# A change to a kernel

A Trainium2 kernel in Tile for eight cores. Each change is traced through the code before it is run; then its result is given, and at the end why.

## The inputs

From the reference program:

~~~python
D_MODEL = 1024
BATCH = 1
SEQ = 2048
DEPTH = 1
N_META = 16
GRID_W = 64
HEAD_DIM = 128
N_Q_HEADS = 4
N_KV_HEADS = 2
Q_GROUP = N_Q_HEADS // N_KV_HEADS
ATTN_W = N_Q_HEADS * HEAD_DIM
KV_W = N_KV_HEADS * HEAD_DIM
N_FOURIER_GROUPS = 4
FOURIER_GROUP_W = 128
FOURIER_W = N_FOURIER_GROUPS * FOURIER_GROUP_W
MIX_W = ATTN_W + FOURIER_W
IN_PROJ_W = ATTN_W + 2 * KV_W + FOURIER_W
D_FF = 4 * D_MODEL
Q_BLOCK = 128
ROPE_THETA = 10000.0
ROPE_AXIS_DIM = HEAD_DIM // 2
RMS_EPS = 1e-6
kernel_name = 'hymba_axial_gqa_fnet_encoder_block'
_drawn_inputs = setup_float32
def setup_float32(seed: int = 0) -> dict:
    key = jax.random.key(0)
    ks = jax.random.split(key, 16)
    f32 = jnp.float32
    def gain(k, shape):
        return 1.0 + 0.02 * jax.random.normal(k, shape, f32)
    x = jax.random.normal(ks[0], (BATCH, SEQ, D_MODEL), f32)
    meta_tokens = jax.random.normal(ks[1], (N_META, D_MODEL), f32)
    g_mix = gain(ks[2], (DEPTH, D_MODEL))
    w_in = jax.random.normal(ks[3], (DEPTH, D_MODEL, IN_PROJ_W), f32) * D_MODEL ** -0.5
    g_q = gain(ks[4], (DEPTH, HEAD_DIM))
    g_k = gain(ks[5], (DEPTH, HEAD_DIM))
    w_fourier = jax.random.normal(ks[6], (DEPTH, N_FOURIER_GROUPS, FOURIER_GROUP_W, FOURIER_GROUP_W), f32) * FOURIER_GROUP_W ** -0.5
    g_attn_out = gain(ks[7], (DEPTH, ATTN_W))
    g_fourier_out = gain(ks[8], (DEPTH, FOURIER_W))
    w_out = jax.random.normal(ks[9], (DEPTH, MIX_W, D_MODEL), f32) * MIX_W ** -0.5
    g_mlp = gain(ks[10], (DEPTH, D_MODEL))
    w_up = jax.random.normal(ks[11], (DEPTH, D_MODEL, D_FF), f32) * D_MODEL ** -0.5
    w_down = jax.random.normal(ks[12], (DEPTH, D_FF, D_MODEL), f32) * D_FF ** -0.5
    g_final = gain(ks[13], (D_MODEL,))
    return {'x': x, 'meta_tokens': meta_tokens, 'g_mix': g_mix, 'w_in': w_in, 'g_q': g_q, 'g_k': g_k,
            'w_fourier': w_fourier, 'g_attn_out': g_attn_out, 'g_fourier_out': g_fourier_out, 'w_out': w_out,
            'g_mlp': g_mlp, 'w_up': w_up, 'w_down': w_down, 'g_final': g_final}
def setup_float32(seed=0):
    import zlib
    import numpy as np
    out = dict(_drawn_inputs(seed))
    spreads = {}
    factors = {'g_q': 5.227,
     'g_k': 4.577,
     'g_attn_out': 5.432,
     'g_fourier_out': 5.578,
     'g_mlp': 3.862,
     'g_final': 2.742}
    for name, (base, spread) in spreads.items():
        noise = np.random.default_rng([zlib.crc32(name.encode()), seed]).standard_normal(out[name].shape)
        drawn = base * np.exp(spread * noise) if base else spread * noise
        out[name] = __import__('jax').numpy.asarray(drawn.astype(out[name].dtype))
    for name, factor in factors.items():
        out[name] = (out[name] * factor).astype(out[name].dtype)
    return out
def setup_inputs():
    return {k: jnp.asarray(v).astype(jnp.bfloat16) for k, v in setup_float32(0).items()}
~~~

## The kernel

This version passes the check below.

~~~python
import math
import numpy as np
import concourse.bass as bass
from concourse import mybir
from concourse.replica_groups import CoreAddress, get_dma_mask_from_physical, logical_to_physical_core_id
BF = mybir.dt.bfloat16
F16 = mybir.dt.float16
F32 = mybir.dt.float32
AF = mybir.ActivationFunctionType
OP = mybir.AluOpType
AX = mybir.AxisListType
L = 2064
NM = 16
TOK = 256
EPS = 1e-6
KB = 1024
def input_shard_spec():
    return {
        "x": (None, ("core_a", "core_b", "hbm"), None),
        "w_fourier": (None, ("core_a", "core_b"), None, None),
    }
def _route(src, dst):
    s_, d_ = logical_to_physical_core_id(src), logical_to_physical_core_id(dst)
    a = CoreAddress.from_physical(d_)
    return (a.rid, a.pnc), get_dma_mask_from_physical(s_, d_)
def _rope_tables():
    inv = 10000.0 ** (-np.arange(0, 64, 2, dtype=np.float64) / 64)
    def tab(row, col):
        ar = inv[:, None] * row[None, :]
        ac = inv[:, None] * col[None, :]
        ang = np.concatenate([ar, ar, ac, ac], 0)
        return np.cos(ang), np.sin(ang)
    mc, ms = tab(np.full((NM,), -1.0), np.arange(NM, dtype=np.float64))
    real = np.zeros((8, 128, 2, TOK), np.float16)
    for c in range(8):
        t = np.arange(TOK) + c * TOK
        cc, ss = tab((t // 64).astype(np.float64), (t % 64).astype(np.float64))
        real[c, :, 0], real[c, :, 1] = cc, ss
    meta = np.stack([mc, ms], 1).astype(np.float16)
    return real, meta
def _dft_tables():
    main = np.zeros((2, 128, 2, 2, 4, 264))
    left = np.zeros((2, 5, 2, 2, 264))
    l = np.arange(517)
    wt = np.ones(517)
    wt[0] = wt[516] = 0.5
    for h in range(2):
        for par in range(2):
            k = 512 * h + 2 * np.arange(264) + par
            ang = 2 * np.pi * ((l[:, None] * k[None, :]) % L) / L
            for a, f in ((0, np.cos), (1, np.sin)):
                m = f(ang) * wt[:, None]
                main[h, :, a, par] = m[:512].reshape(4, 128, 264).transpose(1, 0, 2)
                left[h, :, a, par] = m[512:]
    return main.astype(np.float16).reshape(2, 128, 4224), left.astype(np.float16).reshape(2, 5, 1056)
def _small_consts():
    n = np.arange(128)
    ident = np.eye(128)
    R = np.zeros((128, 128))
    for d in range(128):
        if (d % 64) < 32:
            R[d + 32, d] = -1.0
        else:
            R[d - 32, d] = 1.0
    ang = 2 * np.pi * np.outer(n, n) / 128
    s = 1.0 / math.sqrt(128.0)
    return np.concatenate([ident, R, np.cos(ang) * s, np.sin(ang) * s], 1).astype(np.float16)
def kernel(tc, ins, outs):
    nc = tc.nc
    E = mybir.EngineType
    with tc.manual_schedule(engines={E.PE, E.SP, E.Pool}):
        _body(tc, nc, ins, outs)
def _body(tc, nc, ins, outs):
    real_tab, meta_tab = _rope_tables()
    d_rope = nc.inline_tensor(real_tab.reshape(8, 128, 2 * TOK), name="rope_real")
    cst_np = np.concatenate([_small_consts(), meta_tab.reshape(128, 32)], 1)
    d_cst = nc.inline_tensor(np.ascontiguousarray(cst_np), name="small_cst")
    dft_main, dft_left = _dft_tables()
    d_dft = nc.inline_tensor(dft_main, name="dft_main")
    d_dfl = nc.inline_tensor(dft_left, name="dft_left")
    def after(inst, dep):
        tc.add_manual_dep(
            inst.ins, dep.ins.name,
            mybir.DependencyInfo(mybir.DependencyClass.Sync, mybir.DependencyReason.DATA),
            reason="paced load")
    x_d = ins["x"][0]
    w_in = ins["w_in"][0].rearrange("(k p) c -> p k c", p=128)
    w_up = ins["w_up"][0].rearrange("(k p) f -> p k f", p=128)
    w_dn = ins["w_down"][0].rearrange("(c t p) d -> c p t d", p=128, t=4)
    w_o = ins["w_out"][0].rearrange("(k p) d -> p k d", p=128)
    out_d = outs[0][0].rearrange("(r b p) d -> b p r d", b=2, p=128)
    GR = [list(range(8))]
    SC = 1.0 / math.sqrt(128.0)
    with tc.sbuf_pool(name="main", bufs=1) as pool, \
            tc.psum_pool(name="ps", bufs=1) as psp, \
            nc.allow_low_precision(reason="fp16/bf16 operands with fp32 accumulation"):
        def T(off, shape, dt, name):
            return pool.tile(shape, dt, name=name, tag=name, offset=int(off))
        def P(bank, shape, dt, name, off=0):
            return psp.tile(shape, dt, name=name, tag=name, offset=int(bank * 2048 + off))
        wup = [T(i * 8 * KB, [128, 8, 512], BF, f"wup{i}") for i in range(8)]
        wkv = T(64 * KB, [128, 8, 512], BF, "wkv")
        wu = T(72 * KB, [128, 8, 512], BF, "wu")
        wq = T(80 * KB, [128, 8, 512], BF, "wq")
        dft = T(88 * KB, [128, 2, 2, 4, 264], F16, "dft")
        dfl = T(88 * KB + 8448, [5, 2, 2, 264], F16, "dfl")
        fe = T(99 * KB, [128, 1034], F16, "fe")
        fo = T(99 * KB + 2080, [128, 1034], F16, "fo")
        kva = [T(107 * KB + b * 8256, [128, 8, 516], F16, f"kva{b}") for b in range(2)]
        usend = T(123.5 * KB, [128, 8, 256], F16, "usend")
        um = T(127.5 * KB, [128, 16], F16, "um")
        B2 = 144 * KB
        ulr = T(B2, [128, 2048], F16, "ulr")
        tt = T(B2 + 4160, [128, 2, 2, 4, 128], F16, "tt")
        ttl = T(B2 + 8256, [5, 2, 2, 128], F16, "ttl")
        xT = T(B2 + 9280, [128, 8, 272], F16, "xT")
        B3 = 160 * KB
        xfq = [T(B3 + b * 4128, [128, 4, 257], F32, f"xf{b}") for b in range(2)]
        xb = T(B3 + 8256, [128, 2, 1024], BF, "xb")
        B3b = B3 + 8256 + 4096
        kvm = [T(B3b + b * 1056, [128, 516], F16, f"kvm{b}") for b in range(2)]
        QT = T(B3b + 2112, [128, 4, 256], F16, "QT")
        B4 = B3b + 2112 + 2048
        ysend = T(B4, [128, 8, 256], F16, "ysend")
        yall = T(B4 + 4 * KB, [128, 8, 256], F16, "yall")
        PT = [T(B4 + 8 * KB + i * 2 * KB, [128, 2, 512], BF, f"PT{i}") for i in range(4)]
        aT = T(B4 + 16 * KB, [128, 4, 256], F16, "aT")
        yT = T(B4 + 18 * KB, [128, 4, 256], F16, "yT")
        B5 = B4 + 20 * KB
        cst = T(B5, [128, 544], F16, "cst")
        tabs = T(B5 + 1088, [128, 2, 272], F16, "tabs")
        idb = T(B5 + 2176, [128, 128], BF, "idb")
        onb = T(B5 + 2432, [128, 128], BF, "onb")
        gst = T(B5 + 2688, [16, 128], BF, "gst")
        gT = T(B5 + 2944, [128, 26], F32, "gT")
        wf = T(B5 + 3072, [128, 128], BF, "wf")
        AB = T(B5 + 3328, [128, 2, 128], F16, "AB")
        gfin = T(B5 + 3840, [128, 1024], BF, "gfin")
        kmeta = T(B5 + 5888, [128, 2, 16], F16, "kmeta")
        gsq = T(B5 + 5952, [128, 2], BF, "gsq")
        sm = T(B5 + 5984, [128, 64], F32, "sm")
        vmeta = T(B5 + 6240, [16, 2, 130], F16, "vmeta")
        xm = T(B5 + 6784, [16, 1024], BF, "xm")
        oall = T(B5 + 8832, [128, 4, 2, 128], F16, "oall")
        ob_ = [oall[:, :, b, :] for b in range(2)]
        jk = T(123.5 * KB, [128, 512], BF, "jk")
        gst1 = T(B5 + 11008, [8, 128], BF, "gst1")
        gqk = T(B5 + 11264, [2, 128], BF, "gqk")
        flg = T(B5 + 10880, [128, 16], F32, "flg")
        flgb = T(B5 + 10944, [128, 1], BF, "flgb")
        flgi = T(B5 + 10976, [1, 1], mybir.dt.int32, "flgi")
        B6 = 128 * KB
        junk = T(B6 + 7 * KB + 512, [128, 1024], BF, "junk")
        hn = T(B6 + 2 * KB, [128, 2, 1024], F16, "hn")
        hnm = T(B6 + 6 * KB, [16, 1024], F16, "hnm")
        ident = cst[:, 0:128]
        Rm = cst[:, 128:256]
        Cc = cst[:, 256:384]
        Sc = cst[:, 384:512]
        xv = x_d.rearrange("(b p) d -> p b d", p=128)
        nc.sync.dma_start(out=xb[:, 0], in_=xv[:, 0])
        nc.scalar.dma_start(out=xb[:, 1], in_=xv[:, 1])
        nc.gpsimd.dma_start(out=xm[:], in_=ins["meta_tokens"][:, :])
        nc.sync.dma_start(out=gst1[0:8, :], in_=ins["g_mix"][0].rearrange("(k p) -> k p", p=128))
        nc.sync.dma_start(out=cst[:, 0:128], in_=d_cst[:, 0:128])
        nc.sync.dma_start(out=wkv[:, :, 0:256], in_=w_in[:, :, 512:768])
        nc.gpsimd.dma_start(out=gqk[0:1, :], in_=ins["g_q"][:, :])
        nc.gpsimd.dma_start(out=gqk[1:2, :], in_=ins["g_k"][:, :])
        nc.sync.dma_start(out=wkv[:, :, 256:512], in_=w_in[:, :, 768:1024])
        nc.sync.dma_start(out=cst[:, 128:544], in_=d_cst[:, 128:544])
        pid = nc.sync.partition_id()
        nc.sync.dma_start(out=tabs[:, :, 0:256], in_=d_rope[bass.ds(pid, 1), :, :].rearrange("o p (a t) -> p (o a) t", a=2))
        for q in range(2):
            nc.sync.dma_start(out=wq[:, 4 * q:4 * q + 4, :], in_=w_in[:, 4 * q:4 * q + 4, 0:512])
        nc.gpsimd.dma_start(out=gst[0:4, :], in_=ins["g_attn_out"][0].rearrange("(k p) -> k p", p=128))
        nc.gpsimd.dma_start(out=gst[4:8, :], in_=ins["g_fourier_out"][0].rearrange("(k p) -> k p", p=128))
        nc.gpsimd.dma_start(out=gst[8:16, :], in_=ins["g_mlp"][0].rearrange("(k p) -> k p", p=128))
        for q in range(2):
            nc.sync.dma_start(out=wu[:, 4 * q:4 * q + 4, :], in_=w_in[:, 4 * q:4 * q + 4, 1024:1536])
        nc.sync.dma_start(out=wf[:], in_=ins["w_fourier"][0, 0])
        pid_v = nc.vector.partition_id()
        pid_t = nc.tensor.partition_id()
        nc.vector.memset(sm[:], 0.0)
        epsT = sm[:, 63:64]
        nc.vector.memset(epsT, EPS)
        nc.scalar.activation(sm[:, 62:63], epsT, AF.Abs_reciprocal_sqrt, bias=epsT, scale=1.0)
        warm = T(B6, [128, 512], BF, "warm")
        nc.vector.memset(onb[:], 1.0)
        nc.vector.memset(warm[:], 0.0)
        pw = P(5, [128, 512], F32, "pw")
        for _ in range(7):
            nc.tensor.matmul(pw[:], onb[:], warm[:], start=True, stop=True)
        for b in range(2):
            nc.vector.memset(kvm[b][:, 256:516].rearrange("p (a f) -> p a f", f=130)[:, :, 128:130], 1.0)
        nc.vector.memset(vmeta[:, :, 128:130], 1.0)
        nc.vector.tensor_copy(out=idb[:], in_=ident)
        def rstd(dst, ss, n, p=128):
            nc.scalar.activation(dst, ss, AF.Abs_reciprocal_sqrt, bias=epsT[0:p], scale=1.0 / n)
        for b in range(2):
            nc.scalar.activation(junk[:], xb[:, b, :], AF.Square, accum_out=sm[:, b:b + 1])
            rstd(sm[:, 4 + b:5 + b], sm[:, b:b + 1], 1024)
            nc.vector.tensor_scalar(out=hn[:, b, :], in0=xb[:, b, :], scalar1=sm[:, 4 + b:5 + b], scalar2=None, op0=OP.mult)
        pg = P(7, [128, 8], BF, "pg")
        nc.tensor.transpose(pg[:], gst1[:], idb[0:8, 0:8])
        nc.vector.tensor_copy(out=gT[:, 0:8], in_=pg[:])
        g_mix, g_q, g_k = gT[:, 0:8], gT[:, 8:9], gT[:, 9:10]
        g_at, g_fo, g_ml = gT[:, 10:14], gT[:, 14:18], gT[:, 18:26]
        nc.scalar.activation(junk[0:16], xm[:], AF.Square, accum_out=sm[0:16, 2:3])
        rstd(sm[0:16, 6:7], sm[0:16, 2:3], 1024, 16)
        nc.vector.tensor_scalar(out=hnm[:], in0=xm[:], scalar1=sm[0:16, 6:7], scalar2=None, op0=OP.mult)
        for b in range(2):
            px = P(b, [128, 8, 128], F16, f"px{b}")
            for k in range(8):
                nc.tensor.transpose(px[:, k, :], hn[:, b, k * 128:(k + 1) * 128], ident)
            for q in range(2):
                ks = slice(4 * q, 4 * q + 4)
                nc.vector.tensor_tensor(out=xT[:, ks, b * 128:128 + b * 128], in0=px[:, ks, :],
                                        in1=g_mix[:, ks].unsqueeze(2).to_broadcast([128, 4, 128]), op=OP.mult)
        pxm = P(6, [128, 8, 16], F16, "pxm")
        def meta_transpose():
            for k in range(8):
                nc.tensor.transpose(pxm[:, k, :], hnm[:, k * 128:(k + 1) * 128], ident[0:16, 0:16])
            nc.vector.tensor_tensor(out=xT[:, :, 256:272], in0=pxm[:],
                                    in1=g_mix.unsqueeze(2).to_broadcast([128, 8, 16]), op=OP.mult)
        nshift = sm[:, 10:11]
        def shift_of_gains():
            pgq = P(7, [128, 2], BF, "pgq")
            nc.tensor.transpose(pgq[:], gqk[:], idb[0:2, 0:2])
            nc.vector.tensor_copy(out=gT[:, 8:10], in_=pgq[:])
            nc.vector.tensor_tensor(out=gsq[:], in0=gT[:, 8:10], in1=gT[:, 8:10], op=OP.mult)
        def shift_of_gains2():
            pgs = P(7, [128, 2], F32, "pgs")
            nc.tensor.matmul(pgs[:], onb[:], gsq[:], start=True, stop=True)
            nc.vector.memset(sm[:, 11:12], 0.5)
            nc.vector.tensor_copy(out=sm[:, 8:10], in_=pgs[:])
            nc.vector.tensor_scalar(out=nshift, in0=sm[:, 8:9], scalar1=sm[:, 9:10], scalar2=1.0 / (128.0 * 128.0), op0=OP.mult, op1=OP.mult)
            nc.gpsimd.tensor_tensor(out=nshift, in0=nshift, in1=sm[:, 11:12], op=OP.pow)
            nc.vector.tensor_scalar(out=nshift, in0=nshift, scalar1=-4.0, scalar2=None, op0=OP.mult)
        rhs_ = {}
        rope_end = {}
        def queue_behind(inst, dep):
            tc.add_manual_dep(inst.ins, dep.ins.name,
                              mybir.DependencyInfo(mybir.DependencyClass.NoSync, mybir.DependencyReason.DATA),
                              reason="queue order")
        def st_(n):
            return 4 * n
        def rope_a(pp, n, g, idx, base):
            qg = T(base, [128, 2, n], F16, f"qg{idx}")
            sq = T(base + st_(n), [128, 2, n], BF, f"sq{idx}")
            nc.scalar.activation(sq[:], pp[:], AF.Square)
            nc.scalar.activation(qg[:], pp[:], AF.Copy, scale=g)
            return qg, sq, base
        def rope_b(st, n, tab, outs_, idx, pr, ps):
            qg, sq, base = st
            rh = T(base + 2 * st_(n), [128, 2, n], F16, f"rh{idx}")
            rhs_[idx] = rh
            t2 = T(base + 3 * st_(n), [128, 2, n], F16, f"t2{idx}")
            for j in range(2):
                nc.tensor.matmul(ps[:, j, :], onb[:], sq[:, j, :], start=True, stop=True)
            for j in range(2):
                nc.tensor.matmul(pr[:, j, :], Rm, qg[:, j, :], start=True, stop=True)
            nc.scalar.activation(rh[:], ps[:], AF.Abs_reciprocal_sqrt, bias=epsT, scale=1.0 / 128)
            cosb = tab[:, 0:1, :].to_broadcast([128, 2, n])
            sinb = tab[:, 1:2, :].to_broadcast([128, 2, n])
            nc.vector.tensor_tensor(out=t2[:], in0=pr[:], in1=sinb, op=OP.mult)
            nc.vector.tensor_tensor(out=qg[:], in0=qg[:], in1=cosb, op=OP.mult)
            nc.vector.tensor_tensor(out=qg[:], in0=qg[:], in1=t2[:], op=OP.add)
            for o_, sl in outs_:
                rope_end[idx] = nc.vector.tensor_tensor(out=o_, in0=qg[:, :, sl], in1=rh[:, :, sl], op=OP.mult)
        ka = {}
        def kproj(b):
            n = 128 + 16 * b
            pk = P(2 + b, [128, 2, n], F32, f"pk{b}")
            for j in range(2):
                for k in range(8):
                    nc.tensor.matmul(pk[:, j, :], wkv[:, k, j * 128:(j + 1) * 128], xT[:, k, b * 128:b * 128 + n],
                                     start=(k == 0), stop=(k == 7))
            ka[b] = rope_a(pk, n, g_k, b, B6 + 10 * KB + b * 2 * KB)
        def vproj(b):
            pv = P(4 + b, [128, 256], F32, f"pv{b}")
            for k in range(8):
                nc.tensor.matmul(pv[:], xT[:, k, b * 128:128 + b * 128], wkv[:, k, 256:512],
                                 start=(k == 0), stop=(k == 7))
            nc.scalar.activation(kvm[b][:, 256:516].rearrange("p (a f) -> p a f", f=130)[:, :, 0:128], pv[:].rearrange("p (j d) -> p j d", j=2), AF.Copy)
        def krope(b):
            kb_ = kvm[b][:, 0:256].rearrange("p (j t) -> p j t", j=2)
            if b == 0:
                kp = P(6, [128, 2, 2, 128], F32, "kp0")
                rope_b(ka[0], 128, tabs[:, :, 0:128], [(kb_, slice(0, 128))], 0, kp[:, 0], kp[:, 1])
            else:
                pr = P(7, [128, 2, 144], F32, "kpr1")
                ps = P(2, [128, 2, 144], F32, "kps1")
                rope_b(ka[1], 144, tabs[:, :, 128:272], [(kb_, slice(0, 128)), (kmeta[:], slice(128, 144))], 1, pr, ps)
        pu = [P(2 + q, [128, 2, 256], F32, f"pu{q}") for q in range(2)]
        us = usend[:].rearrange("p (g h) t -> p g h t", h=2)
        def uproj(g, ks=range(8)):
            for k in ks:
                nc.tensor.matmul(pu[g // 2][:, g % 2, :], wu[:, k, g * 128:(g + 1) * 128], xT[:, k, 0:256],
                                 start=(k == 0), stop=(k == 7))
        def u_out(q):
            gs = slice(2 * q, 2 * q + 2)
            queue_behind(nc.vector.tensor_copy(out=us[:, gs, 0, :], in_=pu[q][:]), rope_end[3])
            nc.vector.tensor_copy(out=us[:, gs, 1, :], in_=us[:, gs, 0, :])
        q_st = {}
        def qproj(q, between=None):
            pq = P(q, [128, 2, 256], F32, f"pq{q}")
            for j in range(2):
                h = 2 * q + j
                if j == 1 and between is not None:
                    between()
                for k in range(8):
                    nc.tensor.matmul(pq[:, j, :], wq[:, k, h * 128:(h + 1) * 128], xT[:, k, 0:256],
                                     start=(k == 0), stop=(k == 7))
            q_st[q] = rope_a(pq, 256, g_q, 2 + q, q * 4 * KB)
        def qrope(q):
            pr = P(4 + 2 * q, [128, 2, 256], F32, f"qpr{q}")
            ps = P(5 + 2 * q, [128, 2, 256], F32, f"qps{q}")
            rope_b(q_st[q], 256, tabs[:, :, 0:256], [(QT[:, 2 * q:2 * q + 2, :], slice(0, 256))], 2 + q, pr, ps)
        shift_of_gains()
        nc.vector.tensor_copy(out=tabs[:, :, 256:272], in_=cst[:, 512:544].rearrange("p (a t) -> p a t", a=2))
        kproj(0)
        meta_transpose()
        vproj(0)
        krope(0)
        kproj(1)
        shift_of_gains2()
        vproj(1)
        qproj(0, lambda: krope(1))
        qproj(1)
        pvm = P(3, [16, 256], F32, "pvm")
        for k in range(8):
            nc.tensor.matmul(pvm[:], xT[:, k, 256:272], wkv[:, k, 256:512], start=(k == 0), stop=(k == 7))
        nc.scalar.activation(vmeta[:, :, 0:128], pvm[:].rearrange("p (j d) -> p j d", j=2), AF.Copy)
        qrope(0)
        uproj(0)
        pg2 = P(7, [128, 16], BF, "pg2")
        nc.tensor.transpose(pg2[:], gst[:], idb[0:16, 0:16])
        nc.vector.tensor_copy(out=gT[:, 10:26], in_=pg2[:])
        uproj(1)
        qrope(1)
        u_out(0)
        pum = P(1, [128, 16], F32, "pum")
        for k in range(8):
            nc.tensor.matmul(pum[:], wu[:, k, bass.ds((pid_t // 2) * 128, 128)], xT[:, k, 256:272], start=(k == 0), stop=(k == 7))
        nc.scalar.activation(um[:], pum[:], AF.Copy)
        nc.scalar.activation(sm[:, 12:13], rhs_[3][:, 0, 0:1], AF.Exp)
        fd = T(80 * KB, [128, 2, 2, 520], F16, "fd")
        def folds():
            for dst, op in ((fe, OP.add), (fo, OP.subtract)):
                nc.vector.tensor_tensor(out=dst[:, 16:1033], in0=ulr[:, 0:1017], in1=ulr[:, 1016:2033][:, ::-1], op=op)
                nc.vector.tensor_tensor(out=dst[:, 1:16], in0=um[:, 1:16], in1=ulr[:, 2033:2048][:, ::-1], op=op)
                queue_behind(nc.vector.tensor_tensor(out=dst[:, 0:1], in0=um[:, 0:1], in1=um[:, 0:1], op=op), rope_end[3])
            for a, src in ((0, fe), (1, fo)):
                for par in range(2):
                    op = OP.add if (a + par) % 2 == 0 else OP.subtract
                    nc.vector.tensor_tensor(out=fd[:, a, par, 0:517], in0=src[:, 0:517], in1=src[:, 516:1033][:, ::-1], op=op)
        def f_ttl():
            ptl = P(6, [5, 2, 2, 128], F32, "ptl")
            for a in range(2):
                for par in range(2):
                    nc.tensor.matmul(ptl[:, a, par, :], fd[:, a, par, 512:517], AB[:, a, :], start=True, stop=True)
            nc.vector.tensor_copy(out=ttl[:], in_=ptl[:])
        def f_tt(a, par):
            pt_ = P(7 - par, [128, 4, 128], F32, f"pT{a}{par}")
            for lt in range(4):
                nc.tensor.matmul(pt_[:, lt, :], fd[:, a, par, lt * 128:(lt + 1) * 128], AB[:, a, :], start=True, stop=True)
            nc.vector.tensor_copy(out=tt[:, a, par], in_=pt_[:])
        ls = 1.0 / math.sqrt(float(L))
        P_ = T(72 * KB, [128, 2, 264], F32, "Psb")
        D_ = T(75 * KB, [128, 528], F16, "Dsb")
        M_ = T(77 * KB, [128, 528], F16, "Msb")
        yf = ysend[:].rearrange("p s t -> p (s t)")
        def f_pq(par, a):
            pp = P(7 - a, [128, 264], F32, f"pPQ{a}{par}")
            for lt in range(4):
                nc.tensor.matmul(pp[:], tt[:, a, par, lt, :], dft[:, a, par, lt, :], start=(lt == 0), stop=False)
            nc.tensor.matmul(pp[:], ttl[:, a, par, :], dfl[:, a, par, :], start=False, stop=True)
            if a == 0:
                nc.vector.tensor_scalar(out=P_[:, par, :], in0=pp[:], scalar1=ls, scalar2=None, op0=OP.mult)
            else:
                for dst, sg in ((D_, -ls), (M_, ls)):
                    nc.vector.scalar_tensor_tensor(out=dst[:].rearrange("p (i r) -> p r i", r=2)[:, par, :], in0=pp[:], scalar=sg,
                                                   in1=P_[:, par, :], op0=OP.mult, op1=OP.add)
        def f_send():
            nc.vector.tensor_copy(out=yf[:, 0:512], in_=D_[:, 16:528])
            nc.vector.tensor_copy(out=yf[:, 512:1024], in_=D_[:, 16:528])
            nc.vector.tensor_copy(out=yf[:, 1024:1536], in_=M_[:, 1:513][:, ::-1])
            nc.vector.tensor_copy(out=yf[:, 1536:2048], in_=yf[:, 1024:1536])
            with tc.collective(replica_groups=GR, shared_outs=[yall[:]], sems=1) as cc:
                (recv,) = cc.sems
                inc = cc.remote_dma_broadcast_einops(yall[:], ysend[:], remote_sem=recv, rearrange="R p S f -> S p R f")
                cc.wait_inc(recv, inc, acquire=[yall[:]])
        def k_tile(t, j):
            if t == 16:
                return kmeta[:, j, :]
            return kva[t // 8][:, t % 8, j * 128:(j + 1) * 128]
        def v_tile(t, j, n=129):
            if t == 16:
                return vmeta[:, j, 0:n]
            return kva[t // 8][:, t % 8, 256 + j * 130:256 + j * 130 + n]
        groups = [(2 * i, 2 * i + 1) for i in range(8)] + [(16,)]
        marks = {}
        accs = [None, None]
        def scores(b, gi):
            ps = P(6 if 9 * b + gi == 1 else 0 if 9 * b + gi == 0 else 2 * ((9 * b + gi + 1) % 2), [128, 2, 512], F32, f"s{b}_{gi}")
            pt = PT[(9 * b + gi) % 4]
            m = 16 if groups[gi][0] == 16 else 128
            for i, t in enumerate(groups[gi]):
                for j in range(2):
                    mm = nc.tensor.matmul(ps[0:m, i, j * 256:(j + 1) * 256].rearrange("p (h q) -> p h q", h=2),
                                          k_tile(t, j), QT[:, 2 * j:2 * j + 2, b * 128:(b + 1) * 128],
                                          start=True, stop=True)
            marks[(b, gi)] = mm
            n = len(groups[gi])
            nc.scalar.activation(pt[0:m, 0:n, :], ps[0:m, 0:n, :], AF.Exp, bias=nshift[0:m], scale=SC)
        def pvmm(b, gi):
            if gi == 0:
                accs[b] = P(4, [128, 4, 256], F32, f"acc{b}")
            pt = PT[(9 * b + gi) % 4]
            m = 16 if groups[gi][0] == 16 else 128
            for i, t in enumerate(groups[gi]):
                for h in range(4):
                    nc.tensor.matmul(accs[b][:, h, 0:129], pt[0:m, i, h * 128:(h + 1) * 128], v_tile(t, h // 2),
                                     start=(t == 0 and h % 2 == 0), stop=(t == 16), skip_group_check=True)
        def normalize(b):
            acc = accs[b]
            lsum = sm[:, 16 + 4 * b:20 + 4 * b]
            nc.vector.tensor_copy(out=lsum.unsqueeze(2), in_=acc[:, :, 128:129])
            if b == 1:
                okl = flg[:, 0:8]
                nc.vector.tensor_scalar(out=okl, in0=sm[:, 16:24], scalar1=1e-22, scalar2=None, op0=OP.is_ge)
                nc.vector.tensor_scalar(out=flg[:, 8:16], in0=sm[:, 16:24], scalar1=1e30, scalar2=None, op0=OP.is_le)
                nc.vector.tensor_tensor(out=okl, in0=okl, in1=flg[:, 8:16], op=OP.mult)
                nc.vector.tensor_reduce(out=flgb[:], in_=okl, axis=AX.X, op=OP.min)
            rl = sm[:, 24 + 4 * b:28 + 4 * b]
            nc.vector.reciprocal(out=rl, in_=lsum)
            nc.vector.tensor_tensor(out=ob_[b], in0=acc[:, :, 0:128],
                                    in1=rl.unsqueeze(2).to_broadcast([128, 4, 128]), op=OP.mult)
        def attn_post(b, bank, tag=""):
            nc.scalar.activation(jk[:].rearrange("p (h d) -> p h d", h=4), ob_[b], AF.Square, accum_out=sm[:, 32 + b:33 + b])
            pt_ = P(bank, [128, 4, 128], F16, f"pat{tag}{b}")
            for h in range(4):
                nc.tensor.transpose(pt_[:, h, :], ob_[b][:, h, :], ident)
            nc.vector.tensor_tensor(out=aT[:, :, b * 128:(b + 1) * 128], in0=pt_[:],
                                    in1=g_at.unsqueeze(2).to_broadcast([128, 4, 128]), op=OP.mult)
        wo = T(128 * KB, [128, 8, 1024], BF, "wo")
        pieces = []
        def bulk(dst, src):
            ld = nc.sync.dma_start(out=dst, in_=src)
            after(ld, pieces[-3] if len(pieces) >= 3 else marks[(0, 2)])
            pieces.append(ld)
        fill = {(0, 6): [f_ttl, lambda: f_tt(0, 0)], (0, 7): [lambda: f_tt(0, 1)], (0, 8): [lambda: f_tt(1, 0)]}
        with tc.collective(replica_groups=GR, shared_outs=[kva[0][:], kva[1][:]], sems=2) as cc:
            incs = [cc.remote_dma_broadcast_einops(kva[b][:], kvm[b][:], remote_sem=cc.sems[b], repeat="R p f -> S p R f")
                    for b in range(2)]
            for s_, i_, t_ in zip(cc.sems, incs, kva):
                cc.wait_inc(s_, i_, acquire=[t_[:]])
        uproj(2)
        pab = P(6, [128, 2, 128], F32, "pab")
        nc.tensor.matmul(pab[:, 0, :], Cc, wf[:], start=True, stop=True)
        nc.tensor.matmul(pab[:, 1, :], Sc, wf[:], start=True, stop=True)
        nc.scalar.activation(AB[:], pab[:, 0:2, :], AF.Copy)
        uproj(3, range(4))
        scores(0, 0)
        uproj(3, range(4, 8))
        u_out(1)
        scores(0, 1)
        with tc.collective(replica_groups=GR, shared_outs=[ulr[:]], sems=1) as cc:
            inc = cc.remote_dma_broadcast_einops(ulr[:].rearrange("p (r t) -> p r t", r=8), usend[:],
                                                 remote_sem=cc.sems[0], rearrange="R p S f -> S p R f")
            cc.wait_inc(cc.sems[0], inc, acquire=[ulr[:]])
        folds()
        for gi in range(2, 9):
            pvmm(0, gi - 2)
            scores(0, gi)
            for f in fill.get((0, gi), []):
                f()
        dft_src = d_dft[bass.ds(pid % 2, 1), :, :].rearrange("o p (a r t k) -> p (o a) r t k", a=2, r=2, t=4)
        for a in range(2):
            bulk(dft[:, a], dft_src[:, a])
        bulk(dfl[:], d_dfl[bass.ds(pid % 2, 1), :, :].rearrange("o p (a r k) -> p (o a) r k", a=2, r=2))
        for q in (2, 3, 0, 1):
            bulk(wo[:, 2 * q:2 * q + 2, :], w_o[:, 2 * q:2 * q + 2, :])
        for i in range(8):
            for q in range(2):
                bulk(wup[i][:, 4 * q:4 * q + 4, :], w_up[:, 4 * q:4 * q + 4, i * 512:(i + 1) * 512])
        nc.sync.dma_start(out=gfin[:], in_=ins["g_final"][:].unsqueeze(0).to_broadcast([128, 1024]))
        pvmm(0, 7)
        f_tt(1, 1)
        scores(1, 0)
        f_pq(0, 0)
        pvmm(0, 8)
        normalize(0)
        f_pq(0, 1)
        scores(1, 1)
        f_pq(1, 0)
        pvmm(1, 0)
        f_pq(1, 1)
        f_send()
        scores(1, 2)
        pvmm(1, 1)
        scores(1, 3)
        pvmm(1, 2)
        scores(1, 4)
        pvmm(1, 3)
        attn_post(0, 6)
        scores(1, 5)
        pvmm(1, 4)
        scores(1, 6)
        pvmm(1, 5)
        scores(1, 7)
        hsel = (pid_v + 2) // 4 % 2
        ysel = T(B4, [128, 4, 256], F16, "ysel")
        ysq = T(B4 + 2 * KB, [128, 4, 256], BF, "ysq")
        nc.vector.tensor_copy(out=ysel[:].unsqueeze(2),
                              in_=yall[:].rearrange("p (g h) t -> p g h t", h=2)[:, :, bass.ds(hsel, 1), :])
        nc.vector.tensor_tensor(out=ysq[:], in0=ysel[:], in1=ysel[:], op=OP.mult)
        nc.vector.tensor_tensor(out=yT[:], in0=ysel[:], in1=g_fo.unsqueeze(2).to_broadcast([128, 4, 256]), op=OP.mult)
        def half_proj(dst, src, k0, b, hf):
            for k in range(4):
                nc.tensor.matmul(dst, src[:, k, b * 128:(b + 1) * 128], wo[:, k0 + k, hf * 512:(hf + 1) * 512],
                                 start=(k == 0), stop=(k == 3))
        pfs = {}
        def fpart(b, hf):
            if hf == 0:
                pfs[b] = P(2 - 2 * b, [128, 2, 512], F32, f"pf{b}")
            half_proj(pfs[b][:, hf, :], yT, 4, b, hf)
        def fadd(b):
            if True:
                nc.vector.scalar_tensor_tensor(out=xfq[b][:, :, 0:256], in0=pfs[b][:].rearrange("p a (i c) -> p (a i) c", i=2), scalar=rf[:, b:b + 1],
                                               in1=xb[:, b, :].rearrange("p (q c) -> p q c", q=4), op0=OP.mult, op1=OP.add)
        pvmm(1, 6)
        scores(1, 8)
        pssf = P(7, [128, 2, 1], F32, "pssf")
        for b in range(2):
            for g in range(4):
                nc.tensor.matmul(pssf[:, b, :], ysq[:, g, b * 128:(b + 1) * 128], onb[:, 0:1], start=(g == 0), stop=(g == 3))
        rf = sm[:, 36:38]
        nc.vector.memset(sm[:, 60:62], -0.5)
        nc.vector.tensor_scalar(out=rf, in0=pssf[:].rearrange("p b o -> p (b o)"), scalar1=1.0 / 512, scalar2=EPS, op0=OP.mult, op1=OP.add)
        nc.gpsimd.tensor_tensor(out=rf, in0=rf, in1=sm[:, 60:62], op=OP.pow)
        pvmm(1, 7)
        fpart(0, 0)
        pvmm(1, 8)
        normalize(1)
        fpart(0, 1)
        fadd(0)
        fpart(1, 0)
        pfl = P(7, [1, 1], F32, "pfl")
        nc.tensor.matmul(pfl[:], flgb[:], onb[:, 0:1], start=True, stop=True)
        nc.vector.tensor_copy(out=flgi[:], in_=pfl[:])
        attn_post(1, 6)
        fpart(1, 1)
        flag = nc.values_load(flgi[0:1, 0:1], min_val=0, max_val=128)
        def redo_with_max():
            pf_ = T(80 * KB, [128, 2064], BF, "fb_p")
            ptf = T(84.5 * KB, [128, 17, 128], BF, "fb_pt")
            qv = QT[:].rearrange("p h t -> p (h t)")
            ov = oall[:].rearrange("p h b d -> p (h b d)")
            with tc.For_i(0, 8) as i:
                j = i // 4
                sA = P(4, [128, 2048], F32, "fb_s")
                sav = P(2, [128, 160], F32, "fb_m")
                sB, av = sav[:, 0:16], sav[:, 16:145]
                q_ = qv[:, bass.ds(i * 128, 128)]
                for t in range(16):
                    nc.tensor.matmul(sA[:, t * 128:(t + 1) * 128], q_, kva[t // 8][:, t % 8, bass.ds(j * 128, 128)],
                                     start=True, stop=True)
                nc.tensor.matmul(sB, q_, kmeta[:].rearrange("p j t -> p (j t)")[:, bass.ds(j * 16, 16)], start=True, stop=True)
                nc.vector.tensor_reduce(out=sm[:, 50:51], in_=sA[:], axis=AX.X, op=OP.max)
                nc.vector.tensor_reduce(out=sm[:, 51:52], in_=sB, axis=AX.X, op=OP.max)
                nc.vector.tensor_tensor(out=sm[:, 52:53], in0=sm[:, 50:51], in1=sm[:, 51:52], op=OP.max)
                nc.vector.tensor_scalar(out=sm[:, 53:54], in0=sm[:, 52:53], scalar1=-SC, scalar2=None, op0=OP.mult)
                nc.scalar.activation(pf_[:, 0:2048], sA[:], AF.Exp, bias=sm[:, 53:54], scale=SC)
                nc.scalar.activation(pf_[:, 2048:2064], sB, AF.Exp, bias=sm[:, 53:54], scale=SC)
                for c in range(3):
                    n = 8 if c < 2 else 1
                    m = 128 if c < 2 else 16
                    pt_ = P(3, [128, 8, 128], BF, f"fb_t{c}")
                    for u in range(n):
                        t = 8 * c + u
                        nc.tensor.transpose(pt_[0:m, u, :], pf_[:, t * 128:t * 128 + m], idb[:])
                    nc.vector.tensor_copy(out=ptf[0:m, 8 * c:8 * c + n, :], in_=pt_[0:m, 0:n, :])
                for t in range(17):
                    if t == 16:
                        v_ = vmeta[:].rearrange("p j f -> p (j f)")[:, bass.ds(j * 130, 129)]
                    else:
                        v_ = kva[t // 8][:, t % 8, bass.ds(j * 130 + 256, 129)]
                    nc.tensor.matmul(av, ptf[0:(16 if t == 16 else 128), t, :], v_, start=(t == 0), stop=(t == 16))
                nc.vector.reciprocal(out=sm[:, 54:55], in_=av[:, 128:129])
                nc.vector.tensor_scalar(out=ov[:, bass.ds(i * 128, 128)], in0=av[:, 0:128], scalar1=sm[:, 54:55], scalar2=None, op0=OP.mult)
            for b in range(2):
                attn_post(b, 3, "fb")
        with tc.If(flag < 128):
            redo_with_max()
        fadd(1)
        mT = T(B3b, [128, 8, 256], BF, "mT")
        hb = [T(B4 + 8 * KB + 2 * KB * b, [128, 1024], BF, f"hb{b}") for b in range(2)]
        jk3 = T(B4 + 12 * KB, [128, 1024], BF, "jk3")
        ra = sm[:, 38:40]
        rstd(ra, sm[:, 32:34], 512)
        def apart(b, hf):
            pa = P((6 + hf) if b == 0 else (4 + hf), [128, 512], F32, f"pa{b}{hf}")
            half_proj(pa[:], aT, 0, b, hf)
            xh = xfq[b][:, 2 * hf:2 * hf + 2, 0:256]
            nc.vector.scalar_tensor_tensor(out=xh, in0=pa[:].rearrange("p (i c) -> p i c", i=2), scalar=ra[:, b:b + 1],
                                           in1=xh, op0=OP.mult, op1=OP.add)
            nc.scalar.activation(hb[b][:, hf * 512:(hf + 1) * 512].rearrange("p (i c) -> p i c", i=2), xh, AF.Copy)
        def mtrans(b, hf):
            pm = P(2 - 2 * b + hf, [128, 4, 128], BF, f"pm{b}{hf}")
            for k in range(4):
                kk = hf * 4 + k
                nc.tensor.transpose(pm[:, k, :], hb[b][:, kk * 128:(kk + 1) * 128], idb[:])
            nc.vector.tensor_tensor(out=mT[:, hf * 4:hf * 4 + 4, b * 128:(b + 1) * 128], in0=pm[:],
                                    in1=g_ml[:, hf * 4:hf * 4 + 4].unsqueeze(2).to_broadcast([128, 4, 128]), op=OP.mult)
        hT = T(B2, [128, 32, 256], BF, "hT")
        ups = {}
        UB = [6, 4, 0, 2]
        def up(f4, bs):
            if f4 not in ups:
                ups[f4] = P(UB[f4 % 4], [128, 4, 256], F32, f"up{f4}")
            pu_ = ups[f4]
            c = slice(bs[0] * 128, (bs[-1] + 1) * 128)
            for i in range(4):
                for k in range(8):
                    nc.tensor.matmul(pu_[:, i, c], wup[f4][:, k, i * 128:(i + 1) * 128], mT[:, k, c],
                                     start=(k == 0), stop=(k == 7), skip_group_check=True)
        def act2(f4):
            rr = T(B4 + (f4 % 2) * 2 * KB, [128, 4, 256], BF, f"rr{f4}")
            nc.scalar.activation(rr[:], ups[f4][:], AF.Relu)
            nc.vector.tensor_tensor(out=hT[:, 4 * f4:4 * f4 + 4, :], in0=rr[:], in1=rr[:], op=OP.mult)
        apart(0, 0)
        apart(0, 1)
        apart(1, 0)
        mtrans(0, 0)
        mtrans(0, 1)
        apart(1, 1)
        def r2_of(b):
            ss = sm[:, 40 + b:41 + b]
            nc.scalar.activation(jk3[:].rearrange("p (q c) -> p q c", q=4), xfq[b][:, :, 0:256], AF.Square, accum_out=ss)
            nc.vector.tensor_scalar(out=ss, in0=ss, scalar1=1.0 / 1024, scalar2=EPS, op0=OP.mult, op1=OP.add)
            nc.vector.reciprocal(out=sm[:, 42 + b:43 + b], in_=ss)
            nc.vector.tensor_copy(out=xfq[b][:, :, 256:257], in_=sm[:, 42 + b:43 + b].unsqueeze(1).to_broadcast([128, 4, 1]))
        up(0, [0])
        mtrans(1, 0)
        mtrans(1, 1)
        up(1, [0])
        up(0, [1])
        act2(0)
        up(1, [1])
        act2(1)
        for b in range(2):
            r2_of(b)
        wdn = [T(64 * KB + i * 8 * KB, [128, 4, 1024], BF, f"wdn{i}") for i in range(8)]
        for i in range(8):
            for q in range(2):
                bulk(wdn[i][:, 2 * q:2 * q + 2, :], w_dn[i][:, 2 * q:2 * q + 2, :])
        CH = [(0, 1), (128, 2), (192, 4), (224, 4)]
        g_f = ins["g_final"]
        gfs, xs, msum, gall = {1: gfin}, [], {}, []
        mm_off = {2: 6 * KB, 4: 6 * KB + 512}
        for c in (2, 4):
            m_ = T(B4 + mm_off[c], [128, c, 128 // c], F32, f"msum{c}")
            if c == 2:
                a0, a1 = ident[:, 0:64], ident[:, 64:128]
            else:
                a0, a1 = msum[2][:, 0, 0:32], msum[2][:, 0, 32:64]
            n = 128 // c
            nc.vector.tensor_tensor(out=m_[:], in0=a0.unsqueeze(1).to_broadcast([128, c, n]),
                                    in1=a1.unsqueeze(1).to_broadcast([128, c, n]), op=OP.add)
            msum[c] = m_
            gfs[c] = T(B4 + (4 if c == 2 else 5) * KB, [128, 1024 // c], BF, f"gfs{c}")
            for q in range(c):
                w = 1024 // c
                nc.sync.dma_start(out=gfs[c][q * n:(q + 1) * n, :], in_=g_f[q * w:(q + 1) * w].unsqueeze(0).to_broadcast([n, w]))
        xs_off = [None, B3 + 8256, B3 + 8256 + 2080, B4 + 14 * KB]
        gall_off = [0, 16 * KB, 24 * KB, 28 * KB]
        for i, (t0, c) in enumerate(CH):
            n = 128 // c
            if i == 3:
                gall.append(T(32 * KB, [32, 8, 1024], BF, "gall3"))
            else:
                gall.append(T(gall_off[i], [128, 8, 1024 // c], BF, f"gall{i}"))
            if c == 1:
                xs.append(xfq[0])
                continue
            x_ = T(xs_off[i], [128, 4 // c, 257], F32, f"xs{i}")
            for q in range(c):
                nc.sync.dma_start(out=x_[q * n:(q + 1) * n], in_=xfq[1][t0 - 128:t0 - 128 + n, q * 4 // c:(q + 1) * 4 // c, :])
            xs.append(x_)
        for f4 in range(2, 8):
            up(f4, [0, 1])
            act2(f4)
        def down(i, hook=None):
            t0, c = CH[i]
            n, w, u = 128 // c, 1024 // c, 4 // c
            acc = sm[:, 44 + 4 * i:48 + 4 * i]
            x_ = xs[i]
            pieces_ = [(0, 2), (2, 4)] if c == 1 else [(0, u)]
            for j, (u0, u1) in enumerate(pieces_):
                po = P([6, 4, 0, 2][i] + j, [128, 256 * (u1 - u0)], F32, f"po{i}{j}")
                for f in range(32):
                    if f == 12 and j == 0 and hook is not None:
                        hook()
                    for q in range(c):
                        nc.tensor.matmul(po[q * n:(q + 1) * n, :], hT[:, f, t0:t0 + n],
                                         wdn[f // 4][:, f % 4, q * w + u0 * 256:q * w + u1 * 256],
                                         start=(f == 0), stop=(f == 31), skip_group_check=True)
                xv_ = x_[:, u0:u1, 0:256]
                nc.vector.scalar_tensor_tensor(out=xv_, in0=po[:].rearrange("p (u d) -> p u d", d=256), scalar=x_[:, 0, 256:257],
                                               in1=xv_, op0=OP.mult, op1=OP.add)
                nc.scalar.activation(jk3[:, 0:256 * (u1 - u0)].rearrange("p (u d) -> p u d", d=256), xv_, AF.Square,
                                     accum_out=acc[:, j:j + 1])
        OB_OFF = [0, 2 * KB, 3 * KB, 3 * KB + 512]
        def final(i):
            t0, c = CH[i]
            u = 4 // c
            acc = sm[:, 44 + 4 * i:48 + 4 * i]
            x_ = xs[i]
            ro = acc[:, 2:3]
            if c == 1:
                nc.vector.tensor_tensor(out=ro, in0=acc[:, 0:1], in1=acc[:, 1:2], op=OP.add)
                rstd(ro, ro, 1024)
            else:
                pss = P([6, 4, 0, 2][i] + 1, [128, 1], F32, f"pss{i}")
                nc.tensor.matmul(pss[:], msum[c][:].rearrange("p c n -> p (c n)"), acc[:, 0:1], start=True, stop=True)
                rstd(ro, pss[:], 1024)
            o_ = T(B4 + 8 * KB + OB_OFF[i], [128, u, 256], BF, f"ob{i}")[:]
            nc.vector.scalar_tensor_tensor(out=o_, in0=x_[:, :, 0:256], scalar=ro,
                                           in1=gfs[c][:].rearrange("p (u d) -> p u d", d=256), op0=OP.mult, op1=OP.mult)
            return o_.rearrange("p u d -> p (u d)")
        ov_ = outs[0][0].rearrange("(r n) d -> n r d", r=8)
        def store(i, own=None, rs=slice(1, 8)):
            t0, c = CH[i]
            n, w = 128 // c, 1024 // c
            dst = outs[0][0].rearrange("(r n) (q w) -> q n r w", r=8, q=c)[:, t0:t0 + n]
            if own is not None:
                nc.sync.dma_start(out=dst[:, :, 0, :], in_=own)
            elif i == 3:
                nc.sync.dma_start(out=ov_[t0:t0 + n, rs, :], in_=gall[3][:, rs, :])
            else:
                for q in range(c):
                    nc.sync.dma_start(out=dst[q, :, rs, :], in_=gall[i][q * n:(q + 1) * n, rs])
        obs = {}
        down(0)
        for i in range(1, 4):
            down(i, lambda: obs.update({i - 1: final(i - 1)}))
        obs[3] = final(3)
        with tc.collective(replica_groups=GR, shared_outs=[g_[:] for g_ in gall], sems=5) as cc:
            for arm in tc.SwitchCoreId([mybir.EngineType.Pool, mybir.EngineType.SP, mybir.EngineType.Activation], n=128):
                r = arm.logical % 8
                if r == 0:
                    cc.wait_entry_barrier(synchronizes=[g_[:] for g_ in gall])
                    bits = [_route(arm.logical + q, arm.logical)[1].bit_count() for q in range(1, 8)]
                    for i in range(3):
                        store(i, obs[i])
                        cc.wait_inc(cc.sems[i], sum(bits), acquire=[gall[i][:]])
                        store(i)
                    store(3, obs[3])
                    cc.wait_inc(cc.sems[3], 4 * sum(bits[:3]), acquire=[gall[3][:, 1:4, :]])
                    store(3, rs=slice(1, 4))
                    cc.wait_inc(cc.sems[4], 4 * sum(bits[3:]), acquire=[gall[3][:, 4:8, :]])
                    store(3, rs=slice(4, 8))
                else:
                    (rid, pnc), mask = _route(arm.logical, arm.logical - r)
                    for i in range(3):
                        cc.remote_dma(gall[i][:, r, :], obs[i], remote_sem=cc.sems[i], pid=pnc, routing_id=rid, dma_engine_mask=mask)
                    for q in range(4):
                        cc.remote_dma(gall[3][:, r, q * 256:(q + 1) * 256], obs[3][q * 32:(q + 1) * 32, :],
                                      remote_sem=cc.sems[3 if r < 4 else 4], pid=pnc, routing_id=rid, dma_engine_mask=mask)
~~~

## The check

Each version is built for the chip and then run in the instruction-level simulator with its race detector on. The run must end, and the outputs must be finite and agree with the reference within bounds. A version can fail by a data race, a semaphore race, a deadlock, NaN or inf, wrong values, a read of memory that it has not written, or a refusal by the build. The simulator fills memory that was never written with NaN and refuses most reads of bytes that still belong to an earlier tile. Tile gives a tile its slot at its first write; tiles of one tag take their slots in the order in which the code first writes them, while other ready work may be reordered; a deadlock over slots is found when the kernel is built.

## Change 1, to the kernel above

~~~diff
--- before.py
+++ after.py
@@ -150,13 +150,17 @@
         flgb = T(B5 + 10944, [128, 1], BF, "flgb")
         flgi = T(B5 + 10976, [1, 1], mybir.dt.int32, "flgi")
         B6 = 128 * KB
-        junk = T(B6 + 7 * KB + 512, [128, 1024], BF, "junk")
+        junk = T(B6 + 7 * KB + 512, [128, 512], BF, "junk")
         hn = T(B6 + 2 * KB, [128, 2, 1024], F16, "hn")
         hnm = T(B6 + 6 * KB, [16, 1024], F16, "hnm")
         ident = cst[:, 0:128]
         Rm = cst[:, 128:256]
         Cc = cst[:, 256:384]
         Sc = cst[:, 384:512]
+        def queue_behind(inst, dep):
+            tc.add_manual_dep(inst.ins, dep.ins.name,
+                              mybir.DependencyInfo(mybir.DependencyClass.NoSync, mybir.DependencyReason.DATA),
+                              reason="queue order")
         xv = x_d.rearrange("(b p) d -> p b d", p=128)
         nc.sync.dma_start(out=xb[:, 0], in_=xv[:, 0])
         nc.scalar.dma_start(out=xb[:, 1], in_=xv[:, 1])
@@ -196,19 +200,28 @@
         nc.vector.tensor_copy(out=idb[:], in_=ident)
         def rstd(dst, ss, n, p=128):
             nc.scalar.activation(dst, ss, AF.Abs_reciprocal_sqrt, bias=epsT[0:p], scale=1.0 / n)
-        for b in range(2):
-            nc.scalar.activation(junk[:], xb[:, b, :], AF.Square, accum_out=sm[:, b:b + 1])
-            rstd(sm[:, 4 + b:5 + b], sm[:, b:b + 1], 1024)
-            nc.vector.tensor_scalar(out=hn[:, b, :], in0=xb[:, b, :], scalar1=sm[:, 4 + b:5 + b], scalar2=None, op0=OP.mult)
+        junkv = T(B6 + 9 * KB + 512, [128, 512], BF, "junkv")
+        def x_stats(b):
+            nc.scalar.activation(junk[:], xb[:, b, 0:512], AF.Square, accum_out=sm[:, b:b + 1])
+            hb_ = sm[:, 12 + b:13 + b]
+            nc.vector.scalar_tensor_tensor(out=junkv[:], in0=xb[:, b, 512:1024], scalar=1.0 / 1024, in1=xb[:, b, 512:1024],
+                                           op0=OP.mult, op1=OP.mult, accum_out=hb_)
+            nc.vector.tensor_scalar(out=hb_, in0=hb_, scalar1=EPS, scalar2=None, op0=OP.add)
+            nc.scalar.activation(sm[:, 4 + b:5 + b], sm[:, b:b + 1], AF.Abs_reciprocal_sqrt, bias=hb_, scale=1.0 / 1024)
+        x_stats(0)
+        hn0 = nc.vector.tensor_scalar(out=hn[:, 0, :], in0=xb[:, 0, :], scalar1=sm[:, 4:5], scalar2=None, op0=OP.mult)
+        x_stats(1)
+        hn1 = nc.scalar.activation(hn[:, 1, :], xb[:, 1, :], AF.Copy, scale=sm[:, 5:6])
         pg = P(7, [128, 8], BF, "pg")
         nc.tensor.transpose(pg[:], gst1[:], idb[0:8, 0:8])
         nc.vector.tensor_copy(out=gT[:, 0:8], in_=pg[:])
         g_mix, g_q, g_k = gT[:, 0:8], gT[:, 8:9], gT[:, 9:10]
         g_at, g_fo, g_ml = gT[:, 10:14], gT[:, 14:18], gT[:, 18:26]
-        nc.scalar.activation(junk[0:16], xm[:], AF.Square, accum_out=sm[0:16, 2:3])
+        junkm = T(B6 + 7 * KB + 512, [16, 1024], BF, "junkm")
+        queue_behind(nc.scalar.activation(junkm[:], xm[:], AF.Square, accum_out=sm[0:16, 2:3]), hn1)
         rstd(sm[0:16, 6:7], sm[0:16, 2:3], 1024, 16)
         nc.vector.tensor_scalar(out=hnm[:], in0=xm[:], scalar1=sm[0:16, 6:7], scalar2=None, op0=OP.mult)
-        for b in range(2):
+        def x_trans(b):
             px = P(b, [128, 8, 128], F16, f"px{b}")
             for k in range(8):
                 nc.tensor.transpose(px[:, k, :], hn[:, b, k * 128:(k + 1) * 128], ident)
@@ -216,6 +229,7 @@
                 ks = slice(4 * q, 4 * q + 4)
                 nc.vector.tensor_tensor(out=xT[:, ks, b * 128:128 + b * 128], in0=px[:, ks, :],
                                         in1=g_mix[:, ks].unsqueeze(2).to_broadcast([128, 4, 128]), op=OP.mult)
+        x_trans(0)
         pxm = P(6, [128, 8, 16], F16, "pxm")
         def meta_transpose():
             for k in range(8):
@@ -238,10 +252,6 @@
             nc.vector.tensor_scalar(out=nshift, in0=nshift, scalar1=-4.0, scalar2=None, op0=OP.mult)
         rhs_ = {}
         rope_end = {}
-        def queue_behind(inst, dep):
-            tc.add_manual_dep(inst.ins, dep.ins.name,
-                              mybir.DependencyInfo(mybir.DependencyClass.NoSync, mybir.DependencyReason.DATA),
-                              reason="queue order")
         def st_(n):
             return 4 * n
         def rope_a(pp, n, g, idx, base):
@@ -268,11 +278,13 @@
             for o_, sl in outs_:
                 rope_end[idx] = nc.vector.tensor_tensor(out=o_, in0=qg[:, :, sl], in1=rh[:, :, sl], op=OP.mult)
         ka = {}
-        def kproj(b):
+        def kproj(b, between=None):
             n = 128 + 16 * b
             pk = P(2 + b, [128, 2, n], F32, f"pk{b}")
             for j in range(2):
                 for k in range(8):
+                    if between is not None and (j, k) == (0, 4):
+                        between()
                     nc.tensor.matmul(pk[:, j, :], wkv[:, k, j * 128:(j + 1) * 128], xT[:, k, b * 128:b * 128 + n],
                                      start=(k == 0), stop=(k == 7))
             ka[b] = rope_a(pk, n, g_k, b, B6 + 10 * KB + b * 2 * KB)
@@ -316,11 +328,10 @@
             pr = P(4 + 2 * q, [128, 2, 256], F32, f"qpr{q}")
             ps = P(5 + 2 * q, [128, 2, 256], F32, f"qps{q}")
             rope_b(q_st[q], 256, tabs[:, :, 0:256], [(QT[:, 2 * q:2 * q + 2, :], slice(0, 256))], 2 + q, pr, ps)
-        shift_of_gains()
         nc.vector.tensor_copy(out=tabs[:, :, 256:272], in_=cst[:, 512:544].rearrange("p (a t) -> p a t", a=2))
-        kproj(0)
+        kproj(0, lambda: (x_trans(1), shift_of_gains()))
+        vproj(0)
         meta_transpose()
-        vproj(0)
         krope(0)
         kproj(1)
         shift_of_gains2()
~~~

### Trace

1. The diff, in order.
 - `junk` shrinks from [128,1024] to [128,512] bf16 at B6+7.5K.
 - `queue_behind` is defined earlier; its later definition is removed.
 - The two-pass statistics loop becomes `x_stats(b)`: ACT squares columns 0:512, DVE squares 512:1024 into new `junkv` (B6+9.5K), and `sm` columns 12 and 13 carry the second half.
 - `hn[:,1]` moves from DVE to ACT `Copy`.
 - The `xm` Square writes new `junkm` [16,1024] and is queued behind `hn1`.
 - The `px` loop becomes `x_trans(b)`, with `x_trans(0)` early.
 - `kproj` gains `between`, called at (j,k)=(0,4); it runs `x_trans(1)` (bank 1) and `shift_of_gains()` (bank 7).
 - `vproj(0)` (bank 4) now precedes `meta_transpose()` (bank 6).

2. Bytes, with B6 = 131072. `hn` covers 133120–137216, `hnm` 137216–139264, `junk` 138752–139776, `junkm` 138752–140800 and `junkv` 140800–141824. The base for b=0 is B6+10K = 141312, so `qg0` covers 141312–141824 and `sq0` starts at 141824. Three overlaps need an order: `junk` with `junkm`, `junkm` with `hnm`, and `junkv` with `qg0`.

3. Can `junkm` take its bytes while `junk` is still to be written by `x_stats(1)`? `queue_behind(nc.scalar.activation(junkm[:], ...), hn1)` holds that Square behind `hn1` on ACT. `hn1` has `scale=sm[:, 5:6]`, which comes from `sm[:, 1:2]`, the accumulator of the second `junk` Square. So both `junk` writes precede it, and the tile release covers the bytes. Neither scratch tile is read by anyone.

4. `hnm` over the head of `junkm`: `hnm` takes `scalar1=sm[0:16, 6:7]`, which `rstd` makes from `sm[0:16, 2:3]`, the accumulator output of the very instruction that writes `junkm`. The DVE write cannot come first. `junk` itself is earlier by step 3.

5. `qg0` over the upper half of `junkv`: is there a schedule in which ACT writes `qg0` before the second DVE write of `junkv`? `qg0` reads `pk0`, whose matmuls with k=4..7 follow the px1 transposes on the PE, an engine under manual order. Those transposes read `hn[:, 1]`, which needs `sm[:, 5:6]`, which needs `bias=hb_` for b=1, which comes from the `junkv` instruction. The chain holds through data and the PE order, and the slot wait agrees with it, so there is neither a cycle nor a race.

6. Arithmetic of `x_stats`. First half: S1 in `sm[:, b]`. Second half: (x·1/1024)·x summed gives S2/1024 in `hb_`; then EPS is added. ACT forms Abs_reciprocal_sqrt(S1/1024 + S2/1024 + EPS), the same value as the old `rstd` with n=1024. Operand widths are 512 in, 512 out, and [128,1] for the accumulator. `scalar_tensor_tensor` here has both inputs in SBUF from partition 0, so the quadrant hazard that the Trainium skill's VectorE page describes does not arise. Its accumulator output is named by `accum_out=hb_`, with op1 a multiply; the printed lines do not show how the builder picks the reduction, and the reading as a sum is what the code rests on.

7. Is `hb_` read stale? On DVE the accumulator write is followed at once by the in-place add of EPS to the same column. The VectorE page warns that its drain does not make a same-engine read-after-write safe. These are traced tile accesses on `sm`, so Tile places the semaphore. The same tracking orders DVE's add with ACT's `bias=hb_`.

8. Columns of `sm`: 0,1 sums; 2 meta; 4,5,6 results; 8–11 for the shift; 12,13 now `hb_`; 16–23 for `lsum`, 24 onward for other values. Column 12 is reused by `nc.scalar.activation(sm[:, 12:13], rhs_[3][:, 0, 0:1], AF.Exp)`. That reads `rhs_[3]`, which lies downstream of `hn0` and hence of the reader of `hb_` for b=0. Column 13 has no other user. `memset(sm[:], 0.0)` precedes all of them.

9. `hn1` on ACT: input bf16 [128,1024], output fp16 of the same shape, with a [128,1] scale. ACTIVATE accepts a pointer scale, and `Copy` here gives x·scale. DVE writes `hn[:, 0]` and ACT `hn[:, 1]`, disjoint bytes.

10. Run `kproj(0, ...)`. j=0, k=0..3: four matmuls into `pk[:, 0, :]`, bank 2, start on k=0, reading `xT[:, k, 0:128]`, which `x_trans(0)` wrote for all eight k in two halves. At k=4 `between` runs once: eight transposes into px1 in bank 1, then `pgq` in bank 7. Then k=4..7 finish the sum, and j=1 runs k=0..7 with no call. Could the inserted transposes spoil the open sum? The Trainium skill's PSUM page says the clearing reaches only the bank holding the output. Banks 1 and 7 are not bank 2. The start of j=1 clears bank 2 after j=0 is complete, and j=0 has no later matmul.

11. Is g_k ready? `ka[b] = rope_a(pk, n, g_k, ...)` is traced after the k loop, and `shift_of_gains()` wrote `gT[:, 8:10]` inside it. The read therefore sees a recorded writer. `gsq` is likewise written before `shift_of_gains2`. `pgq` takes bank 7 after `pg` is copied to `gT[:, 0:8]`; that DVE copy needs only the first PE transpose.

12. `vproj(0)` reads only `xT[:, k, 0:128]`, so the late meta columns do not matter to it. `kproj(1)` reads 128:272: 128:256 from `x_trans(1)`, 256:272 from `meta_transpose()`, both earlier in the trace. Bank 6 passes from `pxm` to `kp0` in `krope(0)`; the release waits for DVE's read of `pxm`, which needs only `g_mix` and the transposes.

13. A wait cycle? PE stops at px1 for ACT's `hn1`, which needs only the x load, `sm` and DVE's `hb_`. It stops at `pxm` for `hnm`, which needs the `xm` Square behind `hn1`. None of these needs a later PE instruction, and the added NoSync edge points from earlier to later in trace order. `queue_behind` is now defined before its first use, and its later calls find the same function.

14. Weighing: no fault is established. The riskiest new access is the write of `qg0` over `junkv`; it closes through `bias=hb_` feeding `hn1`, which feeds the transposes ahead of the rest of `kproj(0)`. The remaining doubt is the accumulator form of `scalar_tensor_tensor`. The forecast is a pass.

Verdict before the run: it passes the check (chance of passing: 88 in 100).

### Result

The version passed the check.

## Why change 1 passed

A near version read memory that it had not written, or went out of bounds:

~~~text
concourse.bass_interp.WorkerFailure: Worker process crashed during simulation: 1 (exit code 1), 2 (exit code 1), 3 (exit code 1), 4 (exit code 1), 5 (exit code 1), 6 (exit code 1), 7 (exit code 1), 8 (exit code 1)
Worker 1 raised RuntimeError: Attempt to read data for sbuf tensor gT_144 (id: 48) accessed memory that's uninitialized
(The other workers' errors are in this exception's `raised`, and on stderr.)
~~~

From that version to this one:

~~~diff
--- before.py
+++ after.py
@@ -330,6 +330,5 @@
             rope_b(q_st[q], 256, tabs[:, :, 0:256], [(QT[:, 2 * q:2 * q + 2, :], slice(0, 256))], 2 + q, pr, ps)
         nc.vector.tensor_copy(out=tabs[:, :, 256:272], in_=cst[:, 512:544].rearrange("p (a t) -> p a t", a=2))
-        kproj(0, lambda: x_trans(1))
-        shift_of_gains()
+        kproj(0, lambda: (x_trans(1), shift_of_gains()))
         vproj(0)
         meta_transpose()
~~~

The riskiest spot is the first read of `gT[:, 9:10]`. `kproj(0, ...)` ends with `ka[b] = rope_a(pk, n, g_k, ...)`, and `rope_a` runs `nc.scalar.activation(qg[:], pp[:], AF.Copy, scale=g)`. Here `g_k` is `gT[:, 9:10]`, and its only writer is `nc.vector.tensor_copy(out=gT[:, 8:10], in_=pgq[:])` inside `shift_of_gains()`.

The deciding rule comes from the code and the message: a traced read depends only on writers traced before it. In this version the lambda `(x_trans(1), shift_of_gains())` runs at (j, k) = (0, 4), so the copy is traced before `rope_a`, and ACT waits for it.

The near version called `shift_of_gains()` after `kproj(0, lambda: x_trans(1))` returned. The ACT read of column 9 was then traced with no writer behind it. The message says that `gT_144` was read uninitialized. It names no column or instruction, but the printed lines leave only column 9: the versions differ only in where the writer of columns 8 and 9 is traced, and the one read of those columns between the two places is the one in `rope_a`. Columns 0 to 7, which `x_trans` reads, already had their writer in both versions. In the kernel before the change, `shift_of_gains()` stood ahead of `kproj(0)`.

The insertion is safe within the open sum: its outputs go to banks 1 and 7, while `pk0` accumulates in bank 2, and the Trainium skill's PSUM page limits the clearing to the output's own bank.

The trace in hindsight. The forecast was right. Step 11 decided it: it named `rope_a` reading `g_k` after the k loop and the `gT[:, 8:10]` write inside the loop, which is the point where the near version broke.

Step 2 is false in its count, "Three overlaps need an order": `junk` (138752–139776) also overlaps `hnm` (137216–139264) in 138752–139264, so among the tiles it lists there are four. Step 4 closes that one.

Step 6 left the accumulator form of `scalar_tensor_tensor` to a reading as a sum, since the builder's choice is not printed. The passing run is consistent with a sum in the simulator, since values agreed with the reference within bounds. It is not a proof, because both mixer outputs are normalized again (`ra`, `rf`) and much of a common error in scale would cancel. Behaviour on a chip was not run.

To carry over. When a setup helper is moved into or past another helper's call, check that each column it writes is written in trace order before the first read, including reads hidden at the end of the called helper, such as a per-partition `scale`.
